# A change to a kernel

A Trainium2 kernel in Tile. Each change is traced through the code before it is run; then its result is given, and at the end why.

## The inputs

From the reference program:

~~~python
D_MODEL = 1024
BATCH = 1
SEQ = 256
DEPTH = 2
N_A_LAYERS = DEPTH // 2
N_B_LAYERS = DEPTH - N_A_LAYERS
N_DENSE = (DEPTH + 1) // 2
N_MOE = DEPTH // 2
RWKV_HEAD = 64
RWKV_HEADS = D_MODEL // RWKV_HEAD
DECAY_LORA = 64
AAA_LORA = 64
GATE_LORA = 160
LNX_EPS = 64e-5
ATTN_HEAD = 64
GROUP_HEADS = 8
DILATED_GROUPS = ((128, 1), (512, 4), (2048, 16))
N_GROUPS = len(DILATED_GROUPS)
Q_WIDTH = N_GROUPS * GROUP_HEADS * ATTN_HEAD
ATTN_OUT = GROUP_HEADS * ATTN_HEAD
Q_BLOCK = 128
ROPE_THETA = 10000.0
D_FF = 2816
N_EXPERTS = 8
TOP_K = 2
D_FF_EXPERT = 3584
MOE_BLOCK = 256
DEEPNORM_ALPHA = (2 * DEPTH) ** 0.25
DEEPNORM_BETA = (8 * DEPTH) ** -0.25
LN_EPS = 1e-5
SUB_MOD = DEPTH * 2 * 3 * D_MODEL
ADA_WIDTH = SUB_MOD + 2 * D_MODEL
kernel_name = 'yoco_rwkv7_dilated_attn_moe'
~~~

The reference program's inputs, by name, type and shape:

~~~text
x: float32 [1, 256, 1024]
c: float32 [1, 1024]
ada_w: float32 [1024, 14336]
ada_b: float32 [14336]
ln_g: float32 [2, 2, 1024]
ln_b: float32 [2, 2, 1024]
rw_mu: float32 [1, 6, 1024]
rw_w_rkv: float32 [1, 1024, 3072]
rw_w0: float32 [1, 1024]
rw_w1: float32 [1, 1024, 64]
rw_w2: float32 [1, 64, 1024]
rw_a0: float32 [1, 1024]
rw_a1: float32 [1, 1024, 64]
rw_a2: float32 [1, 64, 1024]
rw_g1: float32 [1, 1024, 160]
rw_g2: float32 [1, 160, 1024]
rw_k_k: float32 [1, 1024]
rw_k_a: float32 [1, 1024]
rw_r_k: float32 [1, 16, 64]
rw_lnx_g: float32 [1, 1024]
rw_lnx_b: float32 [1, 1024]
rw_w_out: float32 [1, 1024, 1024]
kv_w: float32 [1024, 3072]
attn_w_q: float32 [1, 1024, 1536]
attn_w_o: float32 [1, 512, 1024]
ffn_w_gu: float32 [1, 1024, 5632]
ffn_w_down: float32 [1, 2816, 1024]
moe_router: float32 [1, 1024, 8]
moe_w_gu: float32 [1, 8, 1024, 7168]
moe_w_down: float32 [1, 8, 3584, 1024]
~~~

## The kernel

This version passes the check below. Parts that the changes do not touch are left out, as marked.

~~~python
import math
from contextlib import ExitStack
import numpy as np
import concourse.bass as bass
import concourse.tile as tile
from concourse import mybir
from concourse._compat import with_exitstack
import concourse._compat as _compat
def _warn_once_fixed(msg, *args, **kwargs):
    pass
_compat.warn_once_per_call_stack = _warn_once_fixed
try:
# ... lines 13 to 20 left out
OP = mybir.AluOpType
AX = mybir.AxisListType
D = 1024
S = 256
# ... lines 25 to 35 left out
def _consts():
# ... lines 37 to 58 left out
    for b in range(2):
        qq = b * 128 + p
        nk = 128 * (b + 1)
        kk = np.arange(nk)[None, :]
# ... lines 63 to 72 left out
    for tt in range(2):
        sl = slice(tt * 128, tt * 128 + 128)
# ... lines 75 to 78 left out
def tile_kernel(ctx: ExitStack, tc: tile.TileContext, cst_d, att_d, x, c, ada_w, ada_b, ln_g, ln_b, mu, w_rkv,
# ... lines 80 to 82 left out
    SY = nc.sync
# ... lines 84 to 87 left out
    def ringed(key, bufs, t_):
        r = rings.setdefault(key, [])
        r.append(t_.tensor.name)
        if len(r) > bufs:
            free[t_.tensor.name] = used.get(r.pop(0), 0.0)
        return t_
    def load(t_, src):
        n = 1
        for d_ in t_.shape:
            n *= d_
        k = t_.tensor.name
        clk["DMA"] = max(clk["DMA"], free.get(k, 0.0)) + n * 4 / 360
        rdy[k] = clk["DMA"] + 2000
        SY.dma_start(t_, src)
    HAMT, LAT = 3250, 150
    ham = {"tick": 0, "n": 0, "warm": False, "col": -1}
    class Engine:
        def __init__(self, real, nm):
            self.real, self.nm = real, nm
        def cost(self, op, o, w, start):
# ... lines 108 to 125 left out
            if self.nm == "SC":
                return 55 + n * 0.82 + (0 if op == "copy" else 80)
            return {"V": 70 + n / 0.96, "GP": 60 + n * 2.2 + (70 if n < 512 else 0)}[self.nm]
        def start(self, aps, o=None):
            return max([clk[self.nm]] + [rdy.get(r.tensor.name, 0.0) for r in aps])
        def __getattr__(self, op):
            fn = getattr(self.real, op)
            def call(*a, **kw):
                o = a[0]
                start = max(clk[self.nm], free.get(o.tensor.name, 0.0))
                aps = [r for r in list(a[1:]) + list(kw.values()) if isinstance(r, bass.AP)]
# ... lines 137 to 146 left out
    V, SC, GP, PE = Engine(nc.vector, "V"), Engine(nc.scalar, "SC"), Engine(nc.gpsimd, "GP"), Engine(nc.tensor, "PE")
    PSUM = bass.MemoryType.PSUM
    def dbg(name, ap):
        if name in _DBG:
            SY.dma_start(_DBG[name], ap)
    cp = ctx.enter_context(tc.tile_pool(name="cp", bufs=1))
    mm_pool = ctx.enter_context(tc.tile_pool(name="mm", bufs=4, space=PSUM))
    ps_stack = ExitStack()
    ps_pool = [ps_stack.enter_context(tc.tile_pool(name="ps", bufs=1, space=PSUM))]
    ps_lane, one_bank = [0], [False]
    whl = ctx.enter_context(tc.tile_pool(name="whl", bufs=2))
    adap = ctx.enter_context(tc.tile_pool(name="adap", bufs=1))
    def mmt():
        return ringed("mm", 4, mm_pool.tile([128, 512], F32, name="mmb"))
    def pst(shape=(128, 512), dt=F32):
        if one_bank[0]:
            return ringed("mm", 4, mm_pool.tile(list(shape), dt, name="mmb"))
        if len(ps_pool) == 1:
            ps_lane[0] = (ps_lane[0] + 1) % 4
            return ps_pool[0].tile(list(shape), dt, name="psb", tag=f"psb{ps_lane[0]}")
        return ringed("ps", 4, ps_pool[1].tile(list(shape), dt, name="psb"))
    rw_stack = ExitStack()
    rawr = rw_stack.enter_context(tc.tile_pool(name="rawr", bufs=4))
    raw_pools = [rawr] * 4
    whl_pools = [whl] * 2
    seq = {"raw": 0, "whl": 0}
    def rawt(kk, n):
        seq["raw"] += 1
        return ringed("raw", len(raw_pools),
                      raw_pools[seq["raw"] % len(raw_pools)].tile([128, kk, n], F32, name="raw", tag="raw"))
    def dbg_x(name, t):
        if name in _DBG:
            SY.dma_start(_DBG[name][0, t * 128:(t + 1) * 128], xres[:, t])
# ... lines 180 to 184 left out
    lmT = {b: cst[:, 448 + 64 * i:512 + 64 * i] for i, b in enumerate((2, 4, 8, 16))}
# ... lines 186 to 191 left out
    SY.dma_start(pp_rows[0:8], c.rearrange("b (r p) -> (b r) p", p=128))
    SY.dma_start(pp_rows[8:56], mu.rearrange("l i (r p) -> (l i r) p", p=128))
    SY.dma_start(pp_rows[56:88], ln_g.rearrange("l j (r p) -> (l j r) p", p=128))
    SY.dma_start(pp_rows[88:120], ln_b.rearrange("l j (r p) -> (l j r) p", p=128))
    SY.dma_start(cst, cst_d)
    ones = cp.tile([128, 128], F32, name="ones")
    GP.memset(ones, 1.0)
    identr = cp.tile([128, 128], F32R, name="identr")
    V.tensor_copy(identr, ident)
    ps = pst((128, 120))
# ... lines 202 to 206 left out
    muT = pp[:, 8:56].rearrange("p (i r) -> p i r", r=8)
    lngT = pp[:, 56:88].rearrange("p (l r) -> p l r", r=8)
    lnbT = pp[:, 88:120].rearrange("p (l r) -> p l r", r=8)
    mods = {}
    def ada_end(idx, acc):
        ps = pst((128, 256))
# ... lines 213 to 217 left out
        SC.copy(row, ps)
        yield PE, row
        ps = pst((128, 2, 128))
# ... lines 221 to 223 left out
        o = cp.tile([128, 8], F32, name=f"mod{idx}")
        V.tensor_scalar(o.rearrange("p (g j) -> p g j", j=2), ps.rearrange("p j (g x) -> p g j x", x=32)[:, :, :, 0],
                        0.0 if idx in (0, 3, 6, 9, 12) else 1.0, None, op0=OP.add)
        mods[idx] = o
    def ada_begin(idx, acc=None):
        if acc is None:
            acc = adap.tile([128, D], F32, name="acc", bufs=1)
        GP.memset(acc, 0.0)
        SY.dma_start(acc[0:1], ada_b[idx * D:(idx + 1) * D].rearrange("(o n) -> o n", o=1))
        return acc
    def ada_task(idx, acc=None):
        acc = ada_begin(idx, acc)
        q = 0
        while q < 8:
            n = 1 if len(ps_pool) == 1 else 2
            rw = rawt(n, D)
            load(rw, ada_w[q * 128:(q + n) * 128, idx * D:(idx + 1) * D].rearrange("(k p) n -> p k n", p=128))
            for kk in range(n):
                col = cs_act[:, q:q + 1]
                if q in bg_pool:
                    SC.activation(rw[:, kk], rw[:, kk], AF.Copy, scale=col)
                    GP.tensor_tensor(acc, acc, rw[:, kk], op=OP.add)
                else:
                    V.scalar_tensor_tensor(acc, rw[:, kk], col, acc, op0=OP.mult, op1=OP.add)
                q += 1
                yield
        for _ in ada_end(idx, acc):
            pass
        yield
    def ada_lane(idx):
# ... lines 254 to 260 stand in the diff
                    yield SC, rw
                    SC.activation(rw[:, 0, csl], rw[:, 0, csl], AF.Copy, scale=cs_act[:, q:q + 1])
                for hf in range(2):
# ... lines 264 to 269 stand in the diff
    bg_pool = set()
    def bg_add(*idx):
        bg.extend(ada_task(i) for i in idx)
    def bg_step(n=1):
        while n > 0 and bg:
            try:
                next(bg[0])
                n -= 1
            except StopIteration:
                bg.pop(0)
    def bg_until(idx):
        while idx not in mods:
            bg_step()
    def bcast_mod(idx, pool):
        bg_until(idx)
        o = pool.tile([128, D], F32, name="gate1", bufs=1)
        for hf in range(2):
            ps = pst()
            for i in range(4):
                k = hf * 4 + i
                PE.matmul(ps[:, i * 128:(i + 1) * 128], mods[idx][:, k:k + 1].to_broadcast([128, 128]), ident,
                          start=True, stop=True)
            SC.copy(o[:, hf * 512:(hf + 1) * 512], ps)
# ... lines 293 to 297 left out
        V.tensor_scalar(i, v.bitcast(I32), 1, None, op0=OP.logical_shift_right)
# ... lines 299 to 305 left out
    def rsqrt_g(pool, v, shape, nm, out):
# ... lines 307 to 309 left out
        V.tensor_scalar(i, v.bitcast(I32), 1, None, op0=OP.logical_shift_right)
# ... lines 311 to 317 left out
        out.append(y)
    def round_robin(makers, lanes, others=(), until=None):
        todo, act, others = list(makers), {}, list(others)
        while todo or act or others:
            for lane in range(lanes):
                if lane not in act and todo:
                    act[lane] = todo.pop(0)(lane)
            for lane in list(act):
                if next(act[lane], "end") == "end":
                    del act[lane]
            for g in list(others):
                if next(g, "end") == "end":
                    others.remove(g)
    cnt = [0]
    def split(raw, kk, n, every=0):
        seq["whl"] += 1
        pool = whl_pools[seq["whl"] % len(whl_pools)]
        hi = ringed("whi", len(whl_pools), pool.tile([128, kk, n], F32R, name="whi", tag="whi"))
        lo = ringed("wlo", len(whl_pools), pool.tile([128, kk, n], F32R, name="wlo", tag="wlo"))
        SC.copy(hi, raw)
        cnt[0] += 1
        e = GP if every and cnt[0] % every == 0 else V
        e.tensor_tensor(lo, raw, hi.bitcast(F32), op=OP.subtract)
        return hi, lo
    def mm3(ps, lh, ll, rh, rl, start, stop):
        PE.matmul(ps, lh, rh, start=start, stop=False)
        PE.matmul(ps, lh, rl, start=False, stop=False)
        PE.matmul(ps, ll, rh, start=False, stop=stop)
    def bcast_row(t, src):
        SY.dma_start(t, bass.AP(tensor=src.tensor, offset=src.offset, ap=[[0, 128], [1, t.shape[1]]]))
    def hl_sink(hi, lo):
        def sink(t, hf, tmp):
            sl = slice(t * 128, (t + 1) * 128)
            SC.copy(hi[:, hf * 4:hf * 4 + 4, sl], tmp)
            V.tensor_tensor(lo[:, hf * 4:hf * 4 + 4, sl], tmp, hi[:, hf * 4:hf * 4 + 4, sl].bitcast(F32),
                            op=OP.subtract)
        return sink
    def wstream(w, K, n0, n):
        step = 4 if n <= 512 else 2
        for kq in range(K // (128 * step)):
            rw = rawt(step, n)
            load(rw, w[kq * 128 * step:(kq + 1) * 128 * step, n0:n0 + n].rearrange("(k p) n -> p k n", p=128))
            sub = 1 if n > 512 else 2
            for s0 in range(0, step, sub):
                hi, lo = split(rw[:, s0:s0 + sub], sub, n)
                if s0 == 0 and (n <= 512 or kq % 2 == 0):
                    bg_step(2)
                for s in range(sub):
                    yield kq * step + s0 + s, hi[:, s], lo[:, s]
    def proj2(xh, xl, w, K, n0, n, first=False, mid=()):
        pss = [mmt() for _ in range(2)]
        nk = K // 128
        def mm(t, k, hi, lo):
            sl = slice(t * 128, (t + 1) * 128)
            mm3(pss[t][:, :n], xh[:, k, sl], xl[:, k, sl], hi, lo, k == 0, k == nk - 1)
        kept = []
        for k, hi, lo in wstream(w, K, n0, n):
            mm(0, k, hi, lo)
            if first:
                kept.append((k, hi, lo))
            else:
                mm(1, k, hi, lo)
            if k == 3:
                while mid:
                    mid.pop(0)()
        for x_ in kept:
            mm(1, *x_)
        return pss
    def proj_wide(xh, xl, w, K, last=4, stream=None, mid=()):
        pss = [[mmt() for _ in range(2)] for _ in range(2)]
        nk = K // 128
        def mm(t, k, hi, lo):
            sl = slice(t * 128, (t + 1) * 128)
            for hf in range(2):
                csl = slice(hf * 512, (hf + 1) * 512)
                mm3(pss[t][hf], xh[:, k, sl], xl[:, k, sl], hi[:, csl], lo[:, csl], k == 0, k == nk - 1)
        kept = []
        for k, hi, lo in stream or wstream(w, K, 0, D):
            if k == 2:
                while mid:
                    mid.pop(0)()
            mm(0, k, hi, lo)
            if k >= nk - last:
                kept.append((k, hi, lo))
            else:
                mm(1, k, hi, lo)
        for x_ in kept:
            mm(1, *x_)
        return pss
    up = rw_stack.enter_context(tc.tile_pool(name="up", bufs=2))
    a_stack = ExitStack()
    ap_ = a_stack.enter_context(tc.tile_pool(name="ap", bufs=1))
    hT = ap_.tile([128, 8, S], F32, name="hT")
    xxT = ap_.tile([128, 8, S], F32, name="xxT")
    bg.extend((ada_task(0), ada_task(1, xxT.rearrange("p k s -> p (k s)")[:, 0:D])))
    bg_step(12)
    xload = [up.tile([128, D], F32, name=f"xload{t}", tag=f"ksb{t}", bufs=1) for t in range(2)]
    for t in range(2):
        load(xload[t], x[0, t * 128:(t + 1) * 128])
    for t in range(2):
        for hf in range(2):
            ps = pst((128, 4, 128))
            for i in range(4):
                k = hf * 4 + i
                PE.transpose(ps[:, i], xload[t][:, k * 128:(k + 1) * 128], ident)
            SC.copy(hT[:, hf * 4:hf * 4 + 4, t * 128:(t + 1) * 128], ps)
    bg_until(1)
    sh0, sc0 = mods[0], mods[1]
    def modulate(k):
        V.tensor_scalar(hT[:, k], hT[:, k], sc0[:, k:k + 1], sh0[:, k:k + 1], op0=OP.mult, op1=OP.add)
# ... lines 428 to 519 stand in the diff
    yg = []
    def row_tiles(c_):
        csl = slice(c_ * 256, (c_ + 1) * 256)
        o = []
        for nm, src, n in (("kk", k_k[0], 1), ("ka", k_a[0], 1), ("rk", r_k.rearrange("l h n -> l (h n)")[0], 1),
                           ("lg", lnx_g[0], 2), ("lb", lnx_b[0], 2)):
            o.append(up.tile([128, 256], F32, name=f"row_{nm}", bufs=n))
            bcast_row(o[-1], src[csl])
        return o
    def h4(ap):
        return ap.rearrange("p (h n) -> p h n", n=64)
    def halves(fn):
        fn(slice(0, 64), 0)
        fn(slice(64, 128), 1)
    def bc4(ap, sl=slice(0, 128)):
        return ap[sl].unsqueeze(1).to_broadcast([sl.stop - sl.start, 4, 64])
    def rep(ap):
# ... lines 537 to 542 stand in the diff
        k_ = ksb[t][:, csl]
        if t == 0:
            rows[c_] = row_tiles(c_)
        bkk, bka, brk, blg, blb = rows[c_]
        def lt(nm, tag, shape=(128, 256)):
            return ringed((lane, tag), 1, up.tile(list(shape), F32, name=f"{nm}_{i}", tag=f"L{lane}{tag}", bufs=1))
        def lps(shape):
            return ringed(("ps", lane), 1, ps_pool[0].tile(list(shape), F32, name="psb", tag=f"psb{lane}"))
        def l4(nm, tag):
            return lt(nm, tag, (128, 4, 64))
        def mm64(ps, lh, rh):
            for h in range(4):
                for ch in range(2):
                    sl = slice(ch * 64, ch * 64 + 64)
                    PE.matmul(ps[sl, h], lh(sl, ch, h), rh(sl, ch, h), start=True, stop=True)
        def newton(v, nm):
            i_ = lt(nm + "i", "n0", (128, 4)).bitcast(I32)
            y = lt(nm + "y", "n1", (128, 4))
            a = lt(nm + "a", "n2", (128, 4))
            yield V, v
            V.tensor_scalar(i_, v.bitcast(I32), 1, None, op0=OP.logical_shift_right)
            yield V, i_
# ... lines 565 to 575 left out
        yield PE, lw, la, w2t
        z = lps((128, 2, 256))
        PE.matmul(z[:, 0], lw[0:65, tsl], w2t[0:65, csl], start=True, stop=True)
        PE.matmul(z[:, 1], la[:, tsl], a2t[:, csl], start=True, stop=True)
        kQ = lt("kQ", "t34", (128, 2, 256))
        kkr = kQ[:, 0]
        yield GP, k_
        GP.tensor_tensor(kkr, k_, bkk, op=OP.mult)
        yield SC, z
        sg = lt("sg", "t0")
        SC.activation(sg, z[:, 0], AF.Tanh, scale=0.5)
        ta = lt("ta", "t1")
        SC.activation(ta, z[:, 1], AF.Tanh, scale=0.5)
        yield PE, sg
        cs = lps((128, 256))
        PE.matmul(cs, triI, sg, start=True, stop=True)
# ... lines 592 to 596 left out
        SC.activation(P, cs, AF.Exp, scale=-0.5 * KAPPA, bias=biasP)
        yield V, cs
        V.tensor_tensor(sg, cs, sg, op=OP.subtract)
        yield SC, cs
        Q = kQ[:, 1]
        SC.activation(Q, cs, AF.Exp, scale=0.5 * KAPPA, bias=biasQ)
        yield V, k2
        V.scalar_tensor_tensor(k2, k2, 2.0, k_, op0=OP.add, op1=OP.mult)
        yield SC, sg
        SC.activation(sg, sg, AF.Exp, scale=-0.5 * KAPPA, bias=biasE)
# ... lines 607 to 616 left out
        V.reduce_sum(ss, h4(sq), axis=AX.X)
        yield SC, pcp
        PC = lt("PC", "s1", (128, 2, 2))
        SC.copy(PC, pcp)
        yield V, ss
        V.tensor_scalar(ss, ss, 1e-24, None, op0=OP.max)
        rn = yield from newton(ss, "rn")
        yield V, rn
        V.tensor_tensor(h4(kkr), h4(kkr), rep(rn), op=OP.mult)
# ... lines 626 to 629 left out
        V.tensor_tensor(kkr, kkr, Q, op=OP.mult)
        yield lambda: (c_, t) in rsb
        r_ = rsb[c_, t]
        R = P
        yield V, r_, P
        V.tensor_tensor(R, r_, P, op=OP.mult)
        yield GP, r_
        rk = lt("rk", "t5")
        GP.tensor_tensor(rk, r_, brk, op=OP.mult)
        done[0, c_] = done.get((0, c_), 0) + 1
        yield PE, A, R
        ART = lt("ART", "ART", (128, 2, 2, 2, 64))
        ps = lps((128, 2, 2, 2, 64))
        for src, a in ((A, 0), (R, 1)):
            for p in range(2):
                PE.transpose(ps[:, a, p].rearrange("q c t -> q (c t)"), src[:, p * 128:(p + 1) * 128], ident)
        yield V, kkr
        BKn = lt("BKn", "BKn", (128, 2, 256))
        halves(lambda sl, ch: V.scalar_tensor_tensor(BKn[sl, ch], ta[sl], 1.0, kkr[sl], op0=OP.add, op1=OP.mult))
# ... lines 649 to 652 left out
        for a in range(2):
            SC.copy(ART[:, :, :, a, :], ps[:, a])
        yield PE, BKn
        BKT = lt("BKT", "BS", (128, 2, 2, 128))
        ps = lps((128, 2, 2, 128))
# ... lines 658 to 661 left out
        SC.copy(BKT, ps)
        SM = lt("SM", "SM", (128, 2, 4, 128))
        for par in range(2):
            sl = slice(par * 64, par * 64 + 64)
            yield PE, BKT, ART
            ps = lps((128, 2, 2, 128))
            for ch in range(2):
                for pr in range(2):
                    PE.matmul(ps[:, ch, pr], BKT[sl, pr, ch, :], ART[sl, pr, ch].rearrange("q a t -> q (a t)"),
                              start=True, stop=True)
            for ch in range(2):
                yield V, ps
                V.tensor_tensor(SM[:, ch, par::2, :], ps[:, ch], smask.unsqueeze(1).to_broadcast([128, 2, 128]),
                                op=OP.mult)
        yield GP, k2, rk
        GP.tensor_tensor(rk, rk, k2, op=OP.mult)
# ... lines 678 to 689 left out
        V.tensor_tensor(E, SMA, bc4(lmT1), op=OP.mult)
        yield V, E
        V.tensor_tensor(E, E, bc4(i64), op=OP.add)
        yield V, E
        T = tr32(E)
        for b in (2, 4, 8, 16):
            Nb = l4("Nb", "t1")
            yield GP, SMA
            GP.tensor_tensor(Nb, SMA, bc4(lmT[b]), op=OP.mult)
            yield PE, Nb, T
            ps = lps((128, 4, 64))
            mm64(ps, lambda sl, ch, h: Nb[sl, h], lambda sl, ch, h: T[sl, h])
            yield SC, ps
            halves(lambda sl, ch: SC.copy(X[sl, :, ch * 64:ch * 64 + 64], ps[sl]))
# ... lines 704 to 713 left out
        ps = lps((128, 4, 32))
        for ch in range(2):
            s0, s1 = slice(ch * 64, ch * 64 + 32), slice(ch * 64 + 32, ch * 64 + 64)
            for h in range(4):
                PE.matmul(ps[s1, h], SM[s0, ch, h, 32:64], T[s0, h, 0:32], start=True, stop=True,
                          tile_position=(ch * 64, ch * 64 + 32))
        yield SC, ps
        for ch in range(2):
            s1 = slice(ch * 64 + 32, ch * 64 + 64)
            SC.copy(X[s1, :, 0:32], ps[s1])
        yield PE, X
        ps = lps((128, 4, 32))
# ... lines 726 to 736 left out
        V.reduce_sum(bon, h4(rk), axis=AX.X)
        V.tensor_scalar(bon, bon, 0.5, None, op0=OP.mult)
        yield lambda: (c_, t) in vsb
        v_ = vsb[c_, t]
        yield SC, v_
        SV = lt("SV", "BS", (128, 2, 256))
        SC.copy(SV[64:128, 0], v_[0:64])
        SC.copy(SV[0:64, 1], v_[64:128])
        yield GP,
        GP.memset(SV[0:64, 0], 0.0)
        GP.memset(SV[64:128, 1], 0.0)
        U = l4("U", "t0")
        Y = l4("Y", "t5")
        for ch in range(2):
            sl = slice(ch * 64, ch * 64 + 64)
            yield lambda: ST_n.get(c_, 0) >= t * 2 + ch
            st = ST.get(c_)
            for par in range(2):
# ... lines 755 to 757 left out
                for pr in range(2):
                    h = pr * 2 + par
                    PE.matmul(ps[sl, pr], SM[:, ch, h, 0:64], SV[:, ch, h * 64:(h + 1) * 64], start=True,
                              stop=st is None)
                    if st is not None:
                        PE.matmul(ps[sl, pr], ART[hs, pr, ch, 0], st[hs, pr], start=False, stop=True)
                yield SC, ps
                SC.copy(U[sl, par::2], ps[sl])
            yield PE, U
            ps = lps((128, 4, 64))
            for h in range(4):
                PE.matmul(ps[sl, h], E[sl, h], U[sl, h], start=True, stop=True)
            yield SC, ps
            SC.copy(h4(SV[sl, ch]), ps[sl])
            if not (t == 1 and ch == 1):
# ... lines 773 to 779 left out
                sn = up.tile([128, 2, 64], F32, name=f"ST{c_ % 2}_{ch}", bufs=1)
                pcb = PC[:, :, ch:ch + 1].to_broadcast([128, 2, 64])
                if st is None:
# ... lines 783 to 787 left out
                ST[c_] = sn
                ST_n[c_] = t * 2 + ch + 1
            for par in range(2):
# ... lines 791 to 793 left out
                for pr in range(2):
                    h = pr * 2 + par
                    PE.matmul(ps[sl, pr], SM[:, ch, h, 64:128], SV[:, ch, h * 64:(h + 1) * 64], start=True,
                              stop=st is None)
                    if st is not None:
                        PE.matmul(ps[sl, pr], ART[hs, pr, ch, 1], st[hs, pr], start=False, stop=True)
                yield SC, ps
                SC.copy(Y[sl, par::2], ps[sl])
        yield GP, v_, bon
        GP.tensor_tensor(h4(v_), h4(v_), rep(bon), op=OP.mult)
        yield GP, v_
        GP.tensor_tensor(v_, v_, blb, op=OP.add)
        yield V, Y
        sm = lt("ysum", "s0", (128, 4))
        V.reduce_sum(sm, Y, axis=AX.X)
        yield V, sm
        V.tensor_scalar(sm, sm, -1.0 / 64.0, None, op0=OP.mult)
        yield V, sm
        V.tensor_tensor(Y, Y, rep(sm), op=OP.add)
        yield SC, Y
        yf = Y.rearrange("p h n -> p (h n)")
        sq = lt("ysq", "t1")
        SC.activation(sq, yf, AF.Square)
        yield V, sq
        ss = lt("yss", "s0", (128, 4))
        V.reduce_sum(ss, h4(sq), axis=AX.X)
        yield V, ss
        V.tensor_scalar(ss, ss, 1.0 / 64.0, LNX_EPS, op0=OP.mult, op1=OP.add)
        rn = yield from newton(ss, "yn")
        yield V, rn
        V.tensor_tensor(Y, Y, rep(rn), op=OP.mult)
        yield GP, Y
        GP.tensor_tensor(yf, yf, blg, op=OP.mult)
        yield V, yf, v_
        V.tensor_tensor(yf, yf, v_, op=OP.add)
# ... lines 829 to 835 stand in the diff
        yield lambda: yg
        yield PE, yf
        ps = lps((128, 2, 128))
        for p in range(2):
            PE.transpose(ps[:, p], yf[:, p * 128:(p + 1) * 128], ident)
        yield SC, ps
        SC.copy(yg[0][:, ksl, tsl], ps)
        yield V, ps, yg[0]
# ... lines 844 to 878 stand in the diff
                    yield SC, ps[t]
# ... lines 880 to 885 stand in the diff
        yg.append(ap_.tile([128, 8, S], F32R, name="ygl", tag="xxT"))
# ... lines 887 to 898 stand in the diff
                tsl = slice(t * 128, (t + 1) * 128)
# ... lines 900 to 920 stand in the diff
                if need[0] is PE:
                    tick, f = divmod(at, 3413)
                    warm = ham["warm"] if tick == ham["tick"] else tick == ham["tick"] + 1 and ham["n"] >= HAMT
                    behind = f / 3413 * PACE - (ham["n"] if tick == ham["tick"] else 0)
                    if not warm:
                        at -= (order >= 100) * COLDB
                    elif behind > 0:
                        at -= (order >= 100) * BEHB
                    else:
                        at += (order >= 100) * AHEADB
                if order == 103:
                    at += ADAB
                if best is None or (at, order) < best[0]:
                    best = ((at, order), k_)
            for k_ in [k_ for k_, v in tasks.items() if v[2] is None]:
                del tasks[k_]
                best = None if best and best[1] == k_ else best
# ... lines 938 to 954 stand in the diff
    a_stack.close()
    rw_stack.close()
    ps_stack.close()
    ps_pool.append(ctx.enter_context(tc.tile_pool(name="ps2", bufs=4, space=PSUM)))
    pn = ctx.enter_context(tc.tile_pool(name="pn", bufs=1))
    raw2 = ctx.enter_context(tc.tile_pool(name="raw2", bufs=5))
    raw_pools[:] = [raw2] * 5
    rings.pop("raw")
    whl2 = ctx.enter_context(tc.tile_pool(name="whl2", bufs=2))
    whl_pools.extend([whl2] * 2)
    xres = pn.tile([128, 2, D], F32, name="xres")
    SY.dma_start(xres, x[0].rearrange("(t p) d -> p t d", p=128))
    def ln_rows(l, j):
        gb = pn.tile([128, D], F32, name="lngb")
        bcast_row(gb, ln_g[l, j])
        bb = pn.tile([128, D], F32, name="lnbb")
        bcast_row(bb, ln_b[l, j])
        return gb, bb
    def mod_ab(ln, sc, sh, nm):
        A = pn.tile([128, 8], F32, name=nm + "A")
        V.tensor_tensor(A, lngT[:, ln], sc, op=OP.mult)
        B = pn.tile([128, 8], F32, name=nm + "B")
        V.tensor_tensor(B, lnbT[:, ln], sc, op=OP.mult)
        V.tensor_tensor(B, B, sh, op=OP.add)
        return A, B
    def post_norm_t(t, yps, gate1, gb, bb, mods, final=None):
        u = pn.tile([128, D], F32, name="u", bufs=2)
        st = pn.tile([128, 2, 6], F32, name="bnst", bufs=2)
        for hf in range(2):
            csl = slice(hf * 512, (hf + 1) * 512)
            V.tensor_tensor(u[:, csl], yps[hf], gate1[:, csl], op=OP.mult)
            V.scalar_tensor_tensor(u[:, csl], xres[:, t, csl], ALPHA, u[:, csl], op0=OP.mult, op1=OP.add)
            V.bn_stats(st[:, hf], u[:, csl])
# ... lines 988 to 992 left out
        rs = rsqrt(pn, ve, [128, 1], "ln")
        nm = pn.tile([128, 1], F32, name="bnnm", bufs=2)
        V.scalar_tensor_tensor(nm, mv[:, 0:1], -1.0, rs, op0=OP.mult, op1=OP.mult)
        SC.activation(u, u, AF.Identity, scale=rs, bias=nm)
        yield
        if mods:
            for hf in range(2):
                ps = pst((128, 4, 128))
# ... lines 1001 to 1003 left out
                for A, B, sink in mods:
# ... lines 1005 to 1011 left out
        eng = V if final else GP
        eng.tensor_tensor(u, u, gb, op=OP.mult)
        eng.tensor_tensor(xres[:, t], u, bb, op=OP.add)
        if final:
            final(t)
    def post_norm(yps, *a, **kw):
        for t in range(2):
            for _ in post_norm_t(t, yps[t], *a, **kw):
                pass
    bg_pool.intersection_update((1, 3, 5, 7))
    fstk = ExitStack()
    fp = fstk.enter_context(tc.tile_pool(name="fp", bufs=1))
# ... lines 1024 to 1026 left out
    A, B = mod_ab(0, mods[4], mods[3], "m01")
    xh = fp.tile([128, 8, S], F32R, name="f_xh")
    xl = fp.tile([128, 8, S], F32R, name="f_xl")
    post_norm(ops_, gate00, gb, bb, [(A, B, hl_sink(xh, xl))])
    for t in range(2):
        dbg_x('x1', t)
    fh = fp.tile([128, DFF // 128, S], F32R, name="f_h")
    fl = fp.tile([128, DFF // 128, S], F32R, name="f_l")
    later = []
    def f_tr(t, j, nb, s_):
        ps = pst((128, 4, 128))
        for i in range(nb):
            PE.transpose(ps[:, i], s_[:, i * 128:(i + 1) * 128], ident)
        sl = slice(t * 128, (t + 1) * 128)
        SC.copy(fh[:, j * 4:j * 4 + nb, sl], ps[:, :nb])
        V.tensor_tensor(fl[:, j * 4:j * 4 + nb, sl], ps[:, :nb], fh[:, j * 4:j * 4 + nb, sl].bitcast(F32),
                        op=OP.subtract)
    for j in range(6):
        n = min(512, DFF - j * 512)
        gps = proj2(xh, xl, f_gu[0], D, j * 512, n, first=j == 0, mid=later)
        sg = []
        for t in range(2):
            s_ = fp.tile([128, 512], F32, name="f_s", bufs=4)
            SC.activation(s_[:, :n], gps[t][:, :n], AF.Silu)
            sg.append(s_)
        ups = proj2(xh, xl, f_gu[0], D, DFF + j * 512, n)
        for t in range(2):
            V.tensor_tensor(sg[t][:, :n], sg[t][:, :n], ups[t][:, :n], op=OP.mult)
            later.append(lambda t=t, j=j, nb=n // 128, s_=sg[t]: f_tr(t, j, nb, s_))
# ... lines 1056 to 1061 left out
    SY.dma_start(att, att_d)
# ... lines 1063 to 1068 left out
    Akv, Bkv = mod_ab(1, mods[13], mods[12], "mkv")
    Aq, Bq = mod_ab(1, mods[7], mods[6], "m10")
    kvh = kq.tile([128, 8, S], F32R, name="kvh")
    kvl = kq.tile([128, 8, S], F32R, name="kvl")
    qh = tpl.tile([128, 8, S], F32R, name="qh")
    ql = tpl.tile([128, 8, S], F32R, name="ql")
# ... lines 1075 to 1078 left out
    def rope_T(pss, nm):
        o = tpl.tile([128, 4, S], F32, name=nm)
        def tr(t, raf):
            ps = pst((128, 4, 128))
            for p in range(4):
                PE.transpose(ps[:, p], raf[:, p * 128:(p + 1) * 128], ident)
            SC.copy(o[:, :, t * 128:(t + 1) * 128], ps)
        for t in range(2):
            ra = tpl.tile([128, 8, 64], F32, name="ra", tag="sc_s", bufs=2)
            rb = tpl.tile([128, 8, 64], F32, name="rb")
            p8 = pss[t].rearrange("p (h n) -> p h n", n=64)
            V.tensor_tensor(ra, p8, cosb[t].unsqueeze(1).to_broadcast([128, 8, 64]), op=OP.mult)
            V.tensor_tensor(rb[:, :, 0:32], p8[:, :, 32:64],
                            sinb[t][:, 0:32].unsqueeze(1).to_broadcast([128, 8, 32]), op=OP.mult)
            V.tensor_tensor(rb[:, :, 32:64], p8[:, :, 0:32],
                            sinb[t][:, 32:64].unsqueeze(1).to_broadcast([128, 8, 32]), op=OP.mult)
# ... lines 1095 to 1145 left out
    def attn_out(b):
# ... lines 1147 to 1150 left out
        of = o_.rearrange("p h n -> p (h n)")
        ps = pst((128, 4, 128))
        for p in range(4):
            PE.transpose(ps[:, p], of[:, p * 128:(p + 1) * 128], ident)
        sl = slice(b * 128, (b + 1) * 128)
        SC.copy(oT_h[:, :, sl], ps)
        V.tensor_tensor(oT_l[:, :, sl], ps, oT_h[:, :, sl].bitcast(F32), op=OP.subtract)
    for g in range(3):
        pss = proj2(kvh, kvl, kv_w, D, 1536 + g * 512, 512, mid=later)
# ... lines 1160 to 1175 left out
    def moe_sink(t, hf, tmp):
# ... lines 1177 to 1181 left out
        ps = pst((128, 4, 128))
        for i in range(4):
            PE.transpose(ps[:, i], tmp[:, i], ident)
        csl = slice(hf * 512, (hf + 1) * 512)
# ... lines 1186 to 1189 left out
    def tok_tile(t):
        attn_out(t)
        yield
        pss = [mmt() for _ in range(2)]
# ... lines 1194 to 1196 left out
        for k, hi, lo in wo_w:
            sl = slice(t * 128, (t + 1) * 128)
            for hf in range(2):
                csl = slice(hf * 512, (hf + 1) * 512)
# ... lines 1201 to 1213 left out
        for _ in range(2):
# ... lines 1215 to 1218 left out
    for _ in tok_tile(1):
        pass
    L = pn.tile([128, 2, 8], F32, name="L")
    V.tensor_copy(L, lps[0][:, 0:16].rearrange("p (t e) -> p t e", e=8))
    astk.close()
    ep = ctx.enter_context(tc.tile_pool(name="ep", bufs=1))
# ... lines 1225 to 1233 left out
        V.reduce_max(m, Lx, axis=AX.X)
        cnd = et_(nm + "c")
        V.tensor_tensor(cnd, Lx, b8(m), op=OP.is_equal)
        V.scalar_tensor_tensor(cnd, cnd, -100.0, iota8, op0=OP.mult, op1=OP.add)
        ix = et_(nm + "i", (128, 2))
        V.tensor_reduce(ix, cnd, axis=AX.X, op=OP.min)
        V.tensor_scalar(ix, ix, 100.0, None, op0=OP.add)
        oh = et_(nm + "o")
        V.tensor_tensor(oh, iota8, b8(ix), op=OP.is_equal)
# ... lines 1243 to 1248 left out
    V.tensor_tensor(e2, mx2, mx1, op=OP.subtract)
    SC.activation(e2, e2, AF.Exp)
    wt1 = et_("wt1", (128, 2))
    V.tensor_scalar(wt1, e2, 1.0, None, op0=OP.add)
    V.reciprocal(wt1, wt1)
    V.tensor_tensor(e2, e2, wt1, op=OP.mult)
    M = et_("M")
    V.tensor_tensor(M, oh1, oh2, op=OP.add)
    Wt = et_("Wt")
    V.tensor_tensor(Wt, oh1, b8(wt1), op=OP.mult)
    V.tensor_tensor(oh2, oh2, b8(e2), op=OP.mult)
    V.tensor_tensor(Wt, Wt, oh2, op=OP.add)
# ... lines 1261 to 1272 left out
    V.tensor_scalar(rank, rank, 1000.0, None, op0=OP.add)
    macc = ep.tile([128, 2, D], F32, name="macc")
    class Expert:
        def __init__(self, gu, dn, rcol, wcol, first):
            self.gu, self.dn, self.rcol, self.wcol, self.first = gu, dn, rcol, wcol, first
        def disp(self):
# ... lines 1279 to 1286 left out
            self.xh = ep.tile([128, 8, 128], F32R, name="xeh", bufs=2)
            self.xl = ep.tile([128, 8, 128], F32R, name="xel", bufs=2)
# ... lines 1289 to 1305 left out
        def up(self, j):
# ... lines 1307 to 1317 left out
        def down(self, j):
            if j == 0:
                self.y = [pst(), pst()]
            for k, hi, lo in wstream(self.dn[j * 512:(j + 1) * 512], 512, 0, D):
                for hf in range(2):
                    csl = slice(hf * 512, (hf + 1) * 512)
                    mm3(self.y[hf], self.ah[:, k], self.al[:, k], hi[:, csl], lo[:, csl], j == 0 and k == 0,
                        j == 6 and k == 3)
        def fin(self):
            yh = ep.tile([128, D], F32R, name="yh")
            yl = ep.tile([128, D], F32R, name="yl")
            for hf in range(2):
                csl = slice(hf * 512, (hf + 1) * 512)
                SC.copy(yh[:, csl], self.y[hf])
                V.tensor_tensor(yl[:, csl], self.y[hf], yh[:, csl].bitcast(F32), op=OP.subtract)
            for t in range(2):
                for hf in range(2):
                    csl = slice(hf * 512, (hf + 1) * 512)
# ... lines 1336 to 1392 left out
def kernel(**inputs):
# ... lines 1394 to 1398 left out
    for name, a in [('cst', cst), ('att', att)] + [(n, inputs[n]) for n in _INS]:
        a = np.ascontiguousarray(a)
        arrays[f"in_{name}_dram"] = a
        args.append(nc.dram_tensor(f"in_{name}_dram", a.shape, mybir.dt.from_np(a.dtype), kind="ExternalInput").ap())
    for i, (shape, dtype) in enumerate(_OUTS):
        args.append(nc.dram_tensor(f"out_{i}_dram", shape, mybir.dt.from_np(np.dtype(dtype)),
                                   kind="ExternalOutput").ap())
# ... lines 1406 to 1409 left out
~~~

## The check

Each version is built for the chip and then run in the instruction-level simulator with its race detector on. The run must end, and the outputs must be finite and agree with the reference within bounds. A version can fail by a data race, a semaphore race, a deadlock, NaN or inf, wrong values, a read of memory that it has not written, or a refusal by the build. The simulator fills memory that was never written with NaN and refuses most reads of bytes that still belong to an earlier tile. Tile gives a tile its slot at its first write; tiles of one tag take their slots in the order in which the code first writes them, while other ready work may be reordered; a deadlock over slots is found when the kernel is built. The race detector takes semaphore waits and drains, with what follows from them, as order. Queue order serves between TensorE's matmuls and transposes, except in the row-tile case below; on another engine it does not order a compute instruction's write after an earlier compute instruction's read, whatever the distance. It also counts as data races, when nothing orders them, two engines on one PSUM bank and 32-partition quadrant, reads included; two matmuls from different row tiles of one tiling mode into one bank and quadrant; and two Pool instructions in which different Q7 cores both read or both write the same 16 partitions, the cores being counted from each operand's start partition. A wait on an engine's compute instruction covers its earlier compute instructions. Most reads of SBUF or PSUM bytes last written under another tensor's name are refused, padding included.

## Change 1, to the kernel above

~~~diff
--- before.py
+++ after.py
@@ -254,7 +254,8 @@
         for i in idx:
             acc = ada_begin(i)
             for q in range(8):
-                rw = rawt(1, D)
+                yield lambda: raw_free() and ksb
+                idx, rw = raw_get(1, D)
                 load(rw[:, 0], ada_w[q * 128:(q + 1) * 128, i * D:(i + 1) * D])
                 for hf in range(2):
                     csl = slice(hf * 512, (hf + 1) * 512)
@@ -264,6 +265,8 @@
                     csl = slice(hf * 512, (hf + 1) * 512)
                     yield GP, rw, acc
                     GP.tensor_tensor(acc[:, csl], acc[:, csl], rw[:, 0, csl], op=OP.add)
+                rw_done.add(idx)
+            yield lambda: not mm_open[0]
             yield PE, acc
             yield from ada_end(i, acc)
     bg = []
@@ -428,92 +431,154 @@
         V.tensor_tensor(xxT[:, k, 1:S], hT[:, k, 0:S - 1], hT[:, k, 1:S], op=OP.subtract)
         V.tensor_scalar(xxT[:, k, 0:1], hT[:, k, 0:1], -1.0, None, op0=OP.mult)
     xv = {i: [ap_.tile([128, 8, S], F32R, name=f"x{i}{w}") for w in "hl"] for i in (0, 2)}
-    vtmp = up.tile([128, 4, S], F32, name="vtmp", tag="g2t", bufs=1)
-    def rv_variant(i, k):
-        v = vtmp[:, (2 * k + i // 2) % 4]
-        xh, xl = xv[i]
-        GP.tensor_tensor(v, xxT[:, k], muT[:, i, k:k + 1].to_broadcast([128, S]), op=OP.mult)
-        GP.tensor_tensor(v, v, hT[:, k], op=OP.add)
-        SC.copy(xh[:, k], v)
-        GP.tensor_tensor(xl[:, k], v, xh[:, k].bitcast(F32), op=OP.subtract)
-    def variant(i, k, eng):
-        v = ap_.tile([128, S], F32, name="var", bufs=3)
-        eng.scalar_tensor_tensor(v, xxT[:, k], muT[:, i, k:k + 1], hT[:, k], op0=OP.mult, op1=OP.add)
-        return v
-    KEV = 0
-    def proj_g(i, pss):
-        pss.extend([mmt() for _ in range(2)] for _ in range(2))
-        def prep(k):
-            rw = rawt(1, D)
-            load(rw[:, 0], w_rkv[0, k * 128:k * 128 + 128, i * D:(i + 1) * D])
+    vtmp = up.tile([128, 2, 2, S], F32, name="vtmp", tag="g2t", bufs=1)
+    vtmp = [vtmp[:, 0], vtmp[:, 1]]
+    modn, kmm, mm_open = [0], [0], [True]
+    rwn, rw_done, fed, nfed, nused = [0], set(), {}, [0], [0]
+    loads, kx, xvn = {}, {}, {0: 0, 2: 0}
+    parts = [("k", k, 0, 0) for k in range(8)] + [("rv", c_, i, q) for c_ in range(4) for i in (0, 2) for q in range(2)] \
+        + [("o", k, 0, 0) for k in range(8)]
+    def raw_free():
+        return rwn[0] < 4 or rwn[0] - 4 in rw_done
+    def raw_get(kk, n):
+        rwn[0] += 1
+        return rwn[0] - 1, rawt(kk, n)
+    def loader():
+        for j, (kind, c_, i, q) in enumerate(parts):
+            yield lambda: raw_free() and j < nfed[0] + AHEAD and (j < 26 or 2 in mods)
+            if kind == "rv":
+                idx, rw = raw_get(4, 256)
+                load(rw, w_rkv[0, q * 512:(q + 1) * 512, i * D + c_ * 256:i * D + c_ * 256 + 256].rearrange(
+                    "(k p) n -> p k n", p=128))
+            else:
+                idx, rw = raw_get(1, D)
+                rs = slice(c_ * 128, c_ * 128 + 128)
+                load(rw[:, 0], w_rkv[0, rs, D:2 * D] if kind == "k" else w_out[0, rs])
+            loads[j] = idx, rw
+            if j == 2:
+                load(lw1, w1[0].rearrange("(k p) n -> p k n", p=128))
+                load(la1, a1[0].rearrange("(k p) n -> p k n", p=128))
+                for h in range(2):
+                    load(lg1[h], g1[0, h * 512:(h + 1) * 512].rearrange("(k p) n -> p k n", p=128))
+            if j == 7:
+                SY.dma_start(w2t[96:128], g2[0, 128:160])
+                SY.dma_start(w2t[0:64], w2[0])
+                SY.dma_start(w2t[64:65], w0)
+                SY.dma_start(a2t[0:64], a2[0])
+                SY.dma_start(a2t[64:65], a0)
+    def splitter():
+        for j, (kind, c_, i, q) in enumerate(parts):
+            yield lambda: j in loads and nused[0] >= j - 1
+            idx, rw = loads.pop(j)
+            yield SC, rw
+            seq["whl"] += 1
+            pool = whl_pools[seq["whl"] % len(whl_pools)]
+            sh = [128, 4, 256] if kind == "rv" else [128, 1, D]
+            hi = ringed("whi", len(whl_pools), pool.tile(sh, F32R, name="whi", tag="whi"))
+            lo = ringed("wlo", len(whl_pools), pool.tile(sh, F32R, name="wlo", tag="wlo"))
+            SC.copy(hi, rw)
+            yield V, rw, hi
+            V.tensor_tensor(lo, rw, hi.bitcast(F32), op=OP.subtract)
+            rw_done.add(idx)
+            fed[j] = hi, lo
+            nfed[0] = j + 1
+    def mod_task():
+        for k in range(8):
+            yield lambda: k < len(kx) + 2
+            yield V, hT
             modulate(k)
-            v = variant(i, k, V)
-            xh = ap_.tile([128, S], F32R, name="xh", bufs=2)
-            xl = ap_.tile([128, S], F32R, name="xl", bufs=2)
+            modn[0] = k + 1
+    def variant(i, k, v):
+        V.scalar_tensor_tensor(v, xxT[:, k], muT[:, i, k:k + 1], hT[:, k], op0=OP.mult, op1=OP.add)
+    def kvar_task():
+        for k in range(8):
+            yield lambda: modn[0] > k and kmm[0] >= k - 1
+            yield V, xxT
+            v = vbuf[3]
+            variant(1, k, v)
+            yield SC, v
+            xh = ringed("xh", 2, ap_.tile([128, S], F32R, name="xh", bufs=2))
+            xl = ringed("xl", 2, ap_.tile([128, S], F32R, name="xl", bufs=2))
             SC.copy(xh, v)
+            yield V, v, xh
             V.tensor_tensor(xl, v, xh.bitcast(F32), op=OP.subtract)
-            return xh, xl, *split(rw, 1, D, KEV)
-        nxt_ = prep(0)
+            kx[k] = xh, xl
+    ksb = []
+    def k_task():
+        kps = [[mmt() for _ in range(2)] for _ in range(2)]
         for k in range(8):
-            xh, xl, hi, lo = nxt_
-            rv_variant(0, k)
-            rv_variant(2, k)
-            if k < 7:
-                nxt_ = prep(k + 1)
+            yield lambda: k in kx and k in fed
+            xh, xl = kx[k]
+            hi, lo = fed[k]
             for t in range(2):
-                yield
                 tsl = slice(t * 128, (t + 1) * 128)
                 for cg in range(2):
+                    yield PE, xl, lo
                     csl = slice(cg * 512, (cg + 1) * 512)
-                    mm3(pss[t][cg], xh[:, tsl], xl[:, tsl], hi[:, 0, csl], lo[:, 0, csl], k == 0, k == 7)
-    kps = []
-    for _ in proj_g(1, kps):
-        pass
-    ksb = []
-    for t in range(2):
-        ksb.append(up.tile([128, D], F32, name=f"ksb{t}", tag=f"ksb{t}", bufs=1))
-        for cg in range(2):
-            (SC.copy if cg else V.tensor_copy)(ksb[t][:, cg * 512:(cg + 1) * 512], kps[t][cg])
-    lw1 = rawt(8, 64)
-    SY.dma_start(lw1, w1[0].rearrange("(k p) n -> p k n", p=128))
-    la1 = rawt(8, 64)
-    SY.dma_start(la1, a1[0].rearrange("(k p) n -> p k n", p=128))
-    lg1 = [rawt(4, 160) for _ in range(2)]
-    for q in range(2):
-        SY.dma_start(lg1[q], g1[0, q * 512:(q + 1) * 512].rearrange("(k p) n -> p k n", p=128))
-    g2t = up.tile([128, D], F32, name="g2t", tag="g2t", bufs=1)
-    SY.dma_start(g2t, g2[0, 0:128])
+                    mm3(kps[t][cg], xh[:, tsl], xl[:, tsl], hi[:, 0, csl], lo[:, 0, csl], k == 0, k == 7)
+            kmm[0] = nused[0] = k + 1
+        for t in range(2):
+            o = up.tile([128, D], F32, name=f"ksb{t}", tag=f"ksb{t}", bufs=1)
+            for cg in range(2):
+                yield (SC if cg else V), kps[t][cg]
+                (SC.copy if cg else V.tensor_copy)(o[:, cg * 512:(cg + 1) * 512], kps[t][cg])
+            ksb.append(o)
+        mm_open[0] = False
+    def rvvar_task(i):
+        xh, xl = xv[i]
+        for k in range(8):
+            yield lambda: modn[0] > k
+            yield GP, xxT
+            v = vtmp[i // 2][:, k % 2]
+            GP.tensor_tensor(v, xxT[:, k], muT[:, i, k:k + 1].to_broadcast([128, S]), op=OP.mult)
+            GP.tensor_tensor(v, v, hT[:, k], op=OP.add)
+            yield SC, vtmp[i // 2]
+            SC.copy(xh[:, k], v)
+            yield GP, xh
+            GP.tensor_tensor(xl[:, k], v, xh[:, k].bitcast(F32), op=OP.subtract)
+            xvn[i] = k + 1
+    lw1 = up.tile([128, 8, 64], F32, name="lw1", tag="L0BKn", bufs=1)
+    la1 = up.tile([128, 8, 64], F32, name="la1", tag="L1BKn", bufs=1)
+    lg1 = [up.tile([128, 4, 160], F32, name="lg1", tag=f"L{j}SM", bufs=1) for j in range(2)]
+    vbuf = [up.tile([128, 4, S], F32, name="vbuf", tag="L2SM", bufs=1)[:, j] for j in range(4)]
     w2t = up.tile([128, D], F32, name="w2t", bufs=1)
-    SY.dma_start(w2t[96:128], g2[0, 128:160])
-    SY.dma_start(w2t[0:64], w2[0])
-    SY.dma_start(w2t[64:65], w0)
     a2t = up.tile([65, D], F32, name="a2t", bufs=1)
-    SY.dma_start(a2t[0:64], a2[0])
-    SY.dma_start(a2t[64:65], a0)
     lw = up.tile([128, S], F32, name="lw", bufs=1)
     la = up.tile([65, S], F32, name="la", bufs=1)
     lga = up.tile([128, S], F32, name="lga", bufs=1)
     lgb = lw[96:128]
     GP.memset(lw[64:65], 1.0)
     GP.memset(la[64:65], 1.0)
-    psw = pst((64, S))
-    psa = pst((128, S))[64:128]
-    for k in range(8):
-        v = variant(3, k, V)
-        PE.matmul(psw, lw1[:, k], v, start=k == 0, stop=k == 7)
-        v = variant(4, k, V)
-        PE.matmul(psa, la1[:, k], v, start=k == 0, stop=k == 7)
-    SC.activation(lw[0:64], psw, AF.Tanh)
-    SC.copy(la[0:64], psa)
-    psg = pst((128, S))
-    psg2 = pst((32, S))
-    for k in range(8):
-        v = variant(5, k, V)
-        PE.matmul(psg, lg1[k // 4][:, k % 4, 0:128], v, start=k == 0, stop=k == 7)
-        PE.matmul(psg2, lg1[k // 4][:, k % 4, 128:160], v, start=k == 0, stop=k == 7)
-    for dst, src in ((lga, psg), (lgb, psg2)):
-        SC.activation(dst, src, AF.Tanh, scale=0.5)
-        V.tensor_scalar(dst, dst, 0.5, 0.5, op0=OP.mult, op1=OP.add)
+    g2t = []
+    def lora_task():
+        psw, psa, psg, psg2 = (ringed(("ps", j), 1, ps_pool[0].tile([128, S], F32, name="psb", tag=f"psb{j}"))
+                               for j in range(4))
+        psw, psa, psg2 = psw[0:64], psa[64:128], psg2[0:32]
+        for k in range(8):
+            yield lambda: modn[0] > k
+            vs = []
+            for i in (3, 4, 5):
+                yield V, xxT
+                vs.append(vbuf[i - 3])
+                variant(i, k, vs[-1])
+            yield PE, vs[0], vs[1], lw1, la1
+            PE.matmul(psw, lw1[:, k], vs[0], start=k == 0, stop=k == 7)
+            PE.matmul(psa, la1[:, k], vs[1], start=k == 0, stop=k == 7)
+            for ps, sl in ((psg, slice(0, 128)), (psg2, slice(128, 160))):
+                yield PE, vs[2], lg1[k // 4]
+                PE.matmul(ps, lg1[k // 4][:, k % 4, sl], vs[2], start=k == 0, stop=k == 7)
+        yield SC, psw
+        SC.activation(lw[0:64], psw, AF.Tanh)
+        yield SC, psa
+        SC.copy(la[0:64], psa)
+        for dst, src in ((lga, psg), (lgb, psg2)):
+            yield SC, src
+            SC.activation(dst, src, AF.Tanh, scale=0.5)
+            yield V, dst
+            V.tensor_scalar(dst, dst, 0.5, 0.5, op0=OP.mult, op1=OP.add)
+        yield lambda: xvn[0] == xvn[2] == 8
+        g2t.append(up.tile([128, D], F32, name="g2t", tag="g2t", bufs=1))
+        SY.dma_start(g2t[0], g2[0, 0:128])
     LANES = 4
     ST, ST_n = {}, {}
     rows, rsb, vsb, done = {}, {}, {}, {}
@@ -537,6 +602,7 @@
         return ap.unsqueeze(2).to_broadcast([128, 4, 64])
     def unit(i, lane):
         c_, t = divmod(i, 2)
+        yield lambda: len(ksb) == 2 and g2t
         tsl = slice(t * 128, (t + 1) * 128)
         csl = slice(c_ * 256, (c_ + 1) * 256)
         ksl = slice(c_ * 2, c_ * 2 + 2)
@@ -829,7 +895,7 @@
         done[2, c_] = done.get((2, c_), 0) + 1
         yield PE, lga
         gps = lps((128, 256))
-        PE.matmul(gps, lga[:, tsl], g2t[:, csl], start=True, stop=False)
+        PE.matmul(gps, lga[:, tsl], g2t[0][:, csl], start=True, stop=False)
         PE.matmul(gps, lgb[:, tsl], w2t[96:128, csl], start=False, stop=True, tile_position=(96, 0))
         yield V, yf, gps
         V.tensor_tensor(yf, yf, gps, op=OP.mult)
@@ -844,35 +910,24 @@
         V.tensor_tensor(yg[1][:, ksl, tsl], ps, yg[0][:, ksl, tsl].bitcast(F32), op=OP.subtract)
         done["y", c_] = done.get(("y", c_), 0) + 1
     def rv_task():
-        parts = [(c_, i, q) for c_ in range(4) for i in (0, 2) for q in range(2)]
-        ready = {}
-        def prep(c_, i, q):
-            rw = rawt(4, 256)
-            load(rw, w_rkv[0, q * 512:(q + 1) * 512, i * D + c_ * 256:i * D + c_ * 256 + 256].rearrange(
-                "(k p) n -> p k n", p=128))
-            yield SC, rw
-            seq["whl"] += 1
-            pool = whl_pools[seq["whl"] % len(whl_pools)]
-            hi = ringed("whi", len(whl_pools), pool.tile([128, 4, 256], F32R, name="whi", tag="whi"))
-            lo = ringed("wlo", len(whl_pools), pool.tile([128, 4, 256], F32R, name="wlo", tag="wlo"))
-            SC.copy(hi, rw)
-            yield V, rw, hi
-            V.tensor_tensor(lo, rw, hi.bitcast(F32), op=OP.subtract)
-            ready[c_, i, q] = hi, lo
-        yield from prep(*parts[0])
-        for n, (c_, i, q) in enumerate(parts):
-            if n + 1 < len(parts):
-                yield from prep(*parts[n + 1])
+        yield lambda: len(ksb) == 2
+        for j, (kind, c_, i, q) in enumerate(parts):
+            if kind != "rv":
+                continue
             xh, xl = xv[i]
-            hi, lo = ready.pop((c_, i, q))
+            yield lambda: j in fed
+            hi, lo = fed[j]
             if q == 0:
+                mm_open[0] = True
                 ps = [mmt()[:, 0:256] for _ in range(2)]
             for k in range(4):
+                kk = q * 4 + k
                 for t in range(2):
+                    yield lambda: xvn[i] > kk
                     yield PE, hi, lo, xl, ps[t]
                     tsl = slice(t * 128, (t + 1) * 128)
-                    kk = q * 4 + k
                     mm3(ps[t], xh[:, kk, tsl], xl[:, kk, tsl], hi[:, k], lo[:, k], kk == 0, kk == 7)
+            nused[0] = j + 1
             if q == 1:
                 yield lambda: c_ < 2 or done.get((i, c_ - 2), 0) == 2
                 for t in range(2):
@@ -880,6 +935,7 @@
                     o = up.tile([128, 256], F32, name=f"{'r' if i == 0 else 'v'}sb{t}", bufs=2)
                     SC.copy(o, ps[t])
                     (rsb if i == 0 else vsb)[c_, t] = o
+                mm_open[0] = False
     def yg_task():
         yield lambda: len(vsb) >= 2
         yg.append(ap_.tile([128, 8, S], F32R, name="ygh", tag="hT"))
@@ -887,12 +943,11 @@
     ops_ = []
     def wo_task():
         yield lambda: len(vsb) == 8 and 2 in mods
+        mm_open[0] = True
         ops_.extend([mmt() for _ in range(2)] for _ in range(2))
         for k in range(8):
-            rw = rawt(1, D)
-            load(rw[:, 0], w_out[0, k * 128:(k + 1) * 128])
-            yield SC, rw
-            hi, lo = split(rw, 1, D)
+            yield lambda: 24 + k in fed
+            hi, lo = fed[24 + k]
             for t in range(2):
                 yield lambda: done.get(("y", k // 2), 0) > t
                 yield PE, hi, lo, yg[0], yg[1]
@@ -900,21 +955,23 @@
                 for hf in range(2):
                     csl = slice(hf * 512, (hf + 1) * 512)
                     mm3(ops_[t][hf], yg[0][:, k, tsl], yg[1][:, k, tsl], hi[:, 0, csl], lo[:, 0, csl], k == 0, k == 7)
+            nused[0] = 25 + k
     def spin(n_units, others):
         tasks = {}
         nxt = 0
-        for j, g in enumerate(others):
-            tasks[f"o{j}"] = [100 + j, g, next(g, None)]
+        for order, g in others:
+            tasks[f"o{order}"] = [order, g, next(g, None)]
         while True:
             for lane in range(LANES):
                 if lane not in tasks and nxt < n_units:
                     g = unit(nxt, lane)
                     tasks[lane] = [nxt, g, next(g)]
                     nxt += 1
-            best = None
+            best, moved = None, False
             for k_, (order, g, need) in tasks.items():
                 while callable(need) and need():
                     need = tasks[k_][2] = next(g, None)
+                    moved = True
                 if need is None or callable(need):
                     continue
                 at = need[0].start(need[1:])
@@ -938,17 +995,20 @@
             if not tasks:
                 return
             if best is None:
-                assert nxt < n_units or any(v[2] is None for v in tasks.values()), "stuck"
+                assert moved or nxt < n_units, "stuck"
                 continue
             v = tasks[best[1]]
             v[2] = next(v[1], None)
+    AHEAD = 2
     PACE, COLDB, BEHB, AHEADB, ADAB = 3300, 0, 0, 0, 0
     bg_pool.update(range(8))
     one_bank[0] = True
     with tc.manual_schedule(engines={mybir.EngineType.PE, mybir.EngineType.DVE, mybir.EngineType.Activation,
                                      mybir.EngineType.Pool}):
         if _DBG.get("pr"): print("spin start", clk)
-        spin(8, [rv_task(), yg_task(), wo_task(), ada_lane((3, 4, 2))])
+        spin(8, [(-5, mod_task()), (-4, kvar_task()), (-3, k_task()), (50, splitter()), (51, loader()), (60, lora_task()),
+                 (70, rvvar_task(0)), (71, rvvar_task(2)), (100, rv_task()), (101, yg_task()), (102, wo_task()),
+                 (103, ada_lane((3, 4, 2)))])
         if _DBG.get("pr"): print("spin end", clk)
     bg_add(12, 13, 5, 6, 7, 8, 9, 10, 11)
     one_bank[0] = False
~~~

### Trace

1. Hunks in order.
- `ada_lane`: raw tiles now come through `raw_free`/`raw_get`, and `ada_end` waits on `mm_open`. Touches tags raw and mmb.
- Front part: `proj_g`, `rv_variant` and the straight-line lora code become generators `loader`, `splitter`, `mod_task`, `kvar_task`, `k_task`, `rvvar_task` and `lora_task`. New tiles: `vtmp` (tag g2t), `lw1`/`la1` (L0BKn, L1BKn), `lg1` (L0SM, L1SM), `vbuf` (L2SM). The four psb banks serve lora.
- `unit`: first wait on `ksb` and `g2t`. The gate matmul reads `g2t[0]`.
- `rv_task`, `wo_task`: weights come from `fed`, and `nused` and `mm_open` are updated.
- `spin`: explicit orders and a `moved` flag, with twelve tasks inside `manual_schedule`.

2. `ada_lane`: `for i in idx` followed by `idx, rw = raw_get(1, D)`. Does rebinding `idx` break the loop? The iterator already holds the original tuple, so (3, 4, 2) is walked in full. Each raw index is added to `rw_done` after its last GP add is issued.

3. Raw ring: `rawr` has 4 buffers. Index 4 needs `0 in rw_done`, and index n needs n-4. The splitter adds an index only after both readers of `rw` (`SC.copy(hi, rw)` and the V subtract) are in the stream. The test and `raw_get` run in one `next`, so no other task takes the slot between them. This ring is consistent.

4. whi/wlo ring of 2: the splitter at j waits for `nused[0] >= j - 1`. At j=2 it needs nused 1, set after the k=0 matmuls. At j=8 it needs 7. At j=24 it needs 23, and `nused` is 24 once part 23 is consumed. At j=31 it needs 30, set by wo k=5 (25+5). Two live pairs at most, so it holds.

5. Emission progress: does `loader` stop at j=26 for ever? It needs `2 in mods`, which needs `ada_lane` to pass `not mm_open[0]`. While rv parts are ready `rv_task` may reopen the flag first, but after part 23 it is False, and `wo_task` itself waits on `2 in mods`. The lane holds no raw tile at that wait. Parts 24 and 25 are split without it. No stuck assertion follows here.

6. mmb banks: `k_task` holds 4, with `mm_open` True from the start. Later rv holds 2 and `ada_end` up to 2 in succession, and wo takes 4 after the lane has ended. Four banks suffice.

7. lora PSUM: tags psb0..psb3 give one bank each to `psw`, `psa`, `psg` and `psg2`, so the interleaved accumulation groups do not share a bank. The Trainium skill's PSUM page says a `first_mm` matmul clears bits only in its own bank and the quadrants it writes, so none clears another's. Units use these tags only after `g2t` is filled, which follows the last read of `psg2`.

8. `vtmp`: one `up.tile([128, 2, 2, S], ...)` bound first, then sliced into `[vtmp[:, 0], vtmp[:, 1]]`. One tile, two halves; 2·2·256·4 = 4096 bytes, equal to g2t's 1024·4. `g2t` is created only after `xvn[0] == xvn[2] == 8`, when every access of `vtmp` has been issued. Closed.

9. `lw1`, `la1`: 512 elements against BKn's 2·256 = 512. `lg1`: 640 against SM's 1024, with distinct tags `L{j}SM` for j = 0, 1. Each comprehension pass makes its own tile under its own tag, which is right there. The lora reads end before `g2t` is appended, and units begin after it.

10. `vbuf`: 
`vbuf = [up.tile([128, 4, S], F32, name="vbuf", tag="L2SM", bufs=1)[:, j] for j in range(4)]`.
Is this one tile with four slices? The call to `up.tile` stands inside the comprehension's element expression, so it is evaluated for each j. The result is four separate tiles of [128, 4, 256], all with the tag L2SM, which has one slot. `vbuf[j]` is slice j of the j-th tile. Unlike `vtmp`, no single tile is bound before slicing.

11. Lifetimes of those four. `vbuf[3]` is written by `variant(1, k, v)` for k = 0..7 in `kvar_task`. `lora_task` writes `vbuf[0]`, `vbuf[1]`, `vbuf[2]` for i = 3, 4, 5 at every k and reads them in the matmuls of that k. A tile releases its slot only after all its accessors.
Trip k=0 of lora on V: write `vbuf[0]`, write `vbuf[1]`, write `vbuf[2]`. The first takes the slot. The second needs the same slot, and so needs the release of `vbuf[0]`, whose last readers are the `psw` matmuls of k=7. Those depend on the V write of `vbuf[0]` at k=7, which stands behind the `vbuf[1]` write of k=0 in the V stream.
That is a cycle: `vbuf[1]` first write -> release of `vbuf[0]` -> V write at k=7 -> behind `vbuf[1]` first write.

12. Could reordering rescue it? `manual_schedule` names DVE, PE, Activation and Pool, and its body is not printed. Even with V reordered freely, each PSUM group adds k=0..7 in turn: all of `vbuf[0]`'s eight write/read rounds would have to run before `vbuf[1]`'s first write, against the written order of the matmuls on PE, which `manual_schedule` names too. The generator issues them alternately. `kvar_task` adds the same pattern: k=0 and k=1 of `vbuf[3]` alternate with lora's writes, since lora needs only `modn[0] > k`, and `mod_task` is bounded by `len(kx) + 2`. No printed line closes it.

13. Remaining places. `xh`/`xl` in kvar: two buffers, with `kmm[0] >= k - 1`; k=2 needs kmm 1, consistent. `rvvar_task` alternates `k % 2`, with GP writing `v` after `SC.copy(xh[:, k], v)` of two trips before; Tile's dependency tracking orders the reuse. `rv_task` waits for `xvn[i] > kk` before reading `xv`, so no read precedes its write. `ksb` takes the xload slots after the transposes. `la[64:65]` and `lw[64:65]` are memset before spin.

14. Weighing: the one fault is the single L2SM slot demanded by four interleaved tiles. It is met on every schedule, while the build allocates slots, before any simulation. The other new rings count out. The forecast is a slot deadlock reported by the build.

Verdict before the run: it deadlocks (chance of passing: 4 in 100).

### Result

The version deadlocked.

~~~text
DeadlockException: Deadlock detected!
Tile vbuf_212 (needed by I-284, InstTensorScalarPtr from kernel.py::145) is waiting for a slot of tag 'L2SM' of pool 'up' (bufs=1); all of that tag's slots are held by vbuf_215.
Tile raw_377 (needed by I-378, InstDMACopy from kernel.py::101) is waiting for a slot of tag 'raw' (without tag= or offset=, a tile's tag is its name) of pool 'rawr' (bufs=4); all of that tag's slots are held by raw_250, raw_263, raw_319, raw_348.
Tile g2t_674 (needed by I-675, InstDMACopy from kernel.py::581) is waiting for a slot of tag 'g2t' (without tag= or offset=, a tile's tag is its name) of pool 'up' (bufs=1); all of that tag's slots are held by vtmp_207.
Tile row_kk_686 (needed by I-687, InstDMACopy from kernel.py::350) is waiting for a slot of tag 'row_kk' (without tag= or offset=, a tile's tag is its name) of pool 'up' (bufs=1); all of that tag's slots are held by row_kk_676.
Tile row_ka_688 (needed by I-689, InstDMACopy from kernel.py::350) is waiting for a slot of tag 'row_ka' (without tag= or offset=, a tile's tag is its name) of pool 'up' (bufs=1); all of that tag's slots are held by row_ka_678.
Tile row_rk_690 (needed by I-691, InstDMACopy from kernel.py::350) is waiting for a slot of tag 'row_rk' (without tag= or offset=, a tile's tag is its name) of pool 'up' (bufs=1); all of that tag's slots are held by row_rk_680.
Tile row_lg_1856 (needed by I-1857, InstDMACopy from kernel.py::350) is waiting for a slot of tag 'row_lg' (without tag= or offset=, a tile's tag is its name) of pool 'up' (bufs=2); all of that tag's slots are held by row_lg_682, row_lg_692.
Tile row_lb_1858 (needed by I-1859, InstDMACopy from kernel.py::350) is waiting for a slot of tag 'row_lb' (without tag= or offset=, a tile's tag is its name) of pool 'up' (bufs=2); all of that tag's slots are held by row_lb_684, row_lb_694.
If the tiles on a line above must be live at the same time, raise bufs= for their tag or give some of them another tag.
[cut]
~~~

## Trying a fix

Steps 10 and 11 found this fault: the message's `vbuf_215`, likely the fourth tile, holds the one `L2SM` slot while `vbuf_212`, the first, waits at I-284. The later lines, as far as printed, need no separate cure. One tile must supply all four slices, as `vtmp` does.

~~~diff
--- before.py
+++ after.py
@@ -541,5 +541,6 @@
     la1 = up.tile([128, 8, 64], F32, name="la1", tag="L1BKn", bufs=1)
     lg1 = [up.tile([128, 4, 160], F32, name="lg1", tag=f"L{j}SM", bufs=1) for j in range(2)]
-    vbuf = [up.tile([128, 4, S], F32, name="vbuf", tag="L2SM", bufs=1)[:, j] for j in range(4)]
+    vbuf = up.tile([128, 4, S], F32, name="vbuf", tag="L2SM", bufs=1)
+    vbuf = [vbuf[:, j] for j in range(4)]
     w2t = up.tile([128, D], F32, name="w2t", bufs=1)
     a2t = up.tile([65, D], F32, name="a2t", bufs=1)
~~~

One tile now takes `L2SM` once; its four disjoint slices fill 4096 bytes, exactly the size of `SM`. Units write that tag only after `ksb` and `g2t` are complete, hence after every access of `vbuf`. The four slices now share one `rdy` entry, which can shift the issue order. A second fault in the row tiles, hidden so far, remains possible, but the counted rings favour a pass. Chance of passing: 77 in 100.

The patched version passed the check.

The run confirms that one `vbuf` tile, sliced four ways, ends the deadlock; the patched version was not run on a chip. The patch cures the fault for the check. It takes back no part of the change, and the slices remain disjoint buffers. The feared second fault in the row tiles did not appear. No other printed place needs mending.

## Why change 1 failed

The rule comes from the message and the check: a tile gets its slot at its first write and frees it after its last use, so one slot cannot serve tiles whose uses interleave where their order is fixed, as in `manual_schedule` here.

Before the change, `variant` made a fresh `var` tile at each call, from a tag with `bufs=3`. Each tile was used for one k only, so no slot stayed held across the eight values of k.

On a chip. The build stops while the instructions are being ordered, so no program exists and nothing reaches a chip.

The trace in hindsight. Step 10 decided it: the call inside the comprehension yields four tiles on one slot.

Step 11 is false in "The first takes the slot", said of lora's write of `vbuf[0]`. By the message, the holder is likely `vbuf[3]` from `kvar_task`, and `vbuf[0]` waits. Its cycle through the first write of `vbuf[1]` is thus not the one reported; step 12 names the `kvar_task` pattern, which fits the message. Step 14's "met on every schedule" is more than the run shows: it shows one order, and the body of `manual_schedule` is not printed.

Step 3 is false in "run in one `next`": `spin` runs the test in `need()` and `raw_get` in the `next` right after it. No other task runs between them, so its conclusion stands.

The patched version keeps the raw, weight and PSUM rings of steps 3 to 7 unchanged and passes, so those rings hold under the check.

To carry over. When a change parks several long-lived buffers on one tag, count the calls of `tile()` against the tag's slots: a call inside a list comprehension makes a new tile per pass, while slicing one tile bound beforehand does not. Then check whether the uses of more tiles than there are slots interleave, within one task or across tasks.
